# A change to a kernel

A Trainium2 kernel in Tile. Each change is traced through the code before it is run; then its result is given, and at the end why.

## The inputs

From the reference program:

~~~python
D_MODEL = 1024
BATCH = 1
SEQ = 512
DEPTH = 2
CHUNK = 64
Q_BLOCK = 128
ROPE_THETA = 10000.0
EPS = 1e-6
D_FF = 2816
N_BRANCH = 4
MIX_WIDTH = 512
DA_HEADS = 4
DA_QK_DIM = 64
DA_V_DIM = 128
GLA_HEADS = 4
GLA_DK = 64
GLA_DV = 128
GLA_GATE_RANK = 16
GLA_GATE_TAU = 16.0
SSD_HEADS = 8
SSD_HEAD_DIM = 64
SSD_GROUPS = 2
SSD_STATE = 128
SSD_CONV = 4
SSD_INNER = SSD_HEADS * SSD_HEAD_DIM
SSD_CONV_DIM = SSD_INNER + 2 * SSD_GROUPS * SSD_STATE
RW_HEADS = 8
RW_HEAD = 64
RW_DIM = RW_HEADS * RW_HEAD
RW_DECAY_RANK = 64
RW_A_RANK = 64
RW_GATE_RANK = 128
RW_DECAY_SCALE = 0.606531
RW_GN_EPS = 64e-5
DA_SIZES = (DA_HEADS * 2 * DA_QK_DIM, DA_HEADS * 2 * DA_QK_DIM, DA_HEADS * DA_V_DIM)
GLA_SIZES = (GLA_HEADS * GLA_DK, GLA_HEADS * GLA_DK, GLA_HEADS * GLA_DV, GLA_HEADS * GLA_DV, GLA_GATE_RANK)
SSD_SIZES = (SSD_INNER, SSD_CONV_DIM, SSD_HEADS)
RW_SIZES = (RW_DIM, RW_DIM, RW_DIM, RW_DECAY_RANK, RW_A_RANK, RW_GATE_RANK)
GATE_COLS = N_BRANCH * D_MODEL
~~~

The reference program's inputs, by name, type and shape:

~~~text
x: float32 [1, 512, 1024]
ffn1_norm: float32 [2, 1024]
ffn1_wg: float32 [2, 1024, 2816]
ffn1_wu: float32 [2, 1024, 2816]
ffn1_wd: float32 [2, 2816, 1024]
mix_norm: float32 [2, 1024]
w_in: float32 [2, 1024, 10520]
da_lambda_q1: float32 [2, 64]
da_lambda_k1: float32 [2, 64]
da_lambda_q2: float32 [2, 64]
da_lambda_k2: float32 [2, 64]
da_norm: float32 [2, 128]
gla_gate_w2: float32 [2, 16, 256]
gla_gate_b: float32 [2, 256]
gla_norm: float32 [2, 128]
ssd_conv_w: float32 [2, 4, 1024]
ssd_conv_b: float32 [2, 1024]
ssd_dt_bias: float32 [2, 8]
ssd_a_log: float32 [2, 8]
ssd_d: float32 [2, 8]
ssd_norm: float32 [2, 512]
rw_mu: float32 [2, 1792]
rw_w0: float32 [2, 512]
rw_w2: float32 [2, 64, 512]
rw_a0: float32 [2, 512]
rw_a2: float32 [2, 64, 512]
rw_g2: float32 [2, 128, 512]
rw_k_k: float32 [2, 512]
rw_k_a: float32 [2, 512]
rw_r_k: float32 [2, 512]
rw_norm_w: float32 [2, 512]
rw_norm_b: float32 [2, 512]
w_branch: float32 [2, 4, 512, 1024]
gate_b: float32 [2, 4, 1024]
w_out: float32 [2, 1024, 1024]
ffn2_norm: float32 [2, 1024]
ffn2_wg: float32 [2, 1024, 2816]
ffn2_wu: float32 [2, 1024, 2816]
ffn2_wd: float32 [2, 2816, 1024]
final_norm: float32 [1024]
~~~

## The kernel

This version passes the check below. Parts that the changes do not touch are left out, as marked.

~~~python
import math
from contextlib import ExitStack, contextmanager
from functools import partial
import numpy as np
import concourse.bass as bass
import concourse.tile as tile
from concourse import mybir
F32 = mybir.dt.float32
F32R = mybir.dt.float32r
I32 = mybir.dt.int32
AF = mybir.ActivationFunctionType
ALU = mybir.AluOpType
AX = mybir.AxisListType
PSUM = bass.MemoryType.PSUM
DRAM = bass.MemoryType.DRAM
L, S, D, F, NFT = 2, 512, 1024, 2816, 22
EPS = 1e-6
NG, NR = 19, 30
NORM_PRIO = 200
TAIL = 3
SLACK = (1.0, 2.0)
TAGS = (("os", "os", "rs", "rs"), ("oy", "oy", "pb", "pb"))
BANKS = {"pb": 2, "rs": 2, "os": 2, "oy": 2}
GN_EPS = 64e-5
DECAY = 0.606531
NT = 4
NC = 8
DA_Q, DA_K, DA_V = 0, 512, 1024
GLA_Q, GLA_K, GLA_V, GLA_OG, GLA_LR = 1536, 1792, 2048, 2560, 3072
SSD_Z, SSD_XBC, SSD_DT = 3088, 3600, 4624
RW_R, RW_K, RW_V, RW_WA, RW_G = 4632, 5144, 5656, 6168, 6296
GATES = 6424
FEAT = (
    [("rwa", RW_WA), ("rwg", RW_G)]
    + [(f"rw{n}{p}", o + 128 * p) for p in range(4) for n, o in (("r", RW_R), ("k", RW_K), ("v", RW_V))]
    + [("misc", None)]
    + [(f"gq{p}", GLA_Q + 128 * p) for p in range(2)]
    + [(f"gk{p}", GLA_K + 128 * p) for p in range(2)]
    + [(f"xbc{i}", SSD_XBC + 128 * i) for i in range(8)]
    + [(f"gate{i}", GATES + 128 * i) for i in range(32)]
)
FEAT_AT = {n: i for i, (n, _) in enumerate(FEAT)}
TOK = [("dq", DA_Q), ("dk", DA_K), ("dv", DA_V), ("gv", GLA_V), ("og", GLA_OG), ("z", SSD_Z)]
TOK_AT = {n: i for i, (n, _) in enumerate(TOK)}
PRM = {}
# ... lines 46 to 52 left out
NPRM = _n
ROW = {"dt_bias": (0, 8), "a_log": (8, 8), "ssd_d": (16, 8)}
NROW = 24
CST = {}
# ... lines 57 to 63 left out
NCST = _n
class Body:
    def __init__(self, tc, a, layers=L):
        self.tc, self.nc, self.a = tc, tc.nc, a
        self.layers = layers
    def tt(self, out, in0, in1, op, eng=None):
        return (eng or self.nc.vector).tensor_tensor(out=out, in0=in0, in1=in1, op=op)
    def mul(self, out, in0, in1, eng=None):
        return self.tt(out, in0, in1, ALU.mult, eng)
    def add(self, out, in0, in1, eng=None):
        return self.tt(out, in0, in1, ALU.add, eng)
    def sub(self, out, in0, in1, eng=None):
        return self.tt(out, in0, in1, ALU.subtract, eng)
    def ts(self, out, in0, s1, op0, s2=None, op1=None, eng=None):
        kw = {} if op1 is None else {"op1": op1}
        return (eng or self.nc.vector).tensor_scalar(out=out, in0=in0, scalar1=s1, scalar2=s2, op0=op0, **kw)
    def stt(self, out, in0, s, in1, op0, op1):
        return self.nc.vector.scalar_tensor_tensor(out=out, in0=in0, scalar=s, in1=in1, op0=op0, op1=op1)
    def act(self, out, in_, func, **kw):
        return self.nc.scalar.activation(out=out, in_=in_, func=func, **kw)
    def rsqrt(self, y, a, pool, tag):
        nc = self.nc
        shape = list(a.shape)
        t = pool.tile(shape, F32, tag=tag + "t", name=tag + "t")
# ... lines 88 to 93 left out
        for _ in range(3):
# ... lines 95 to 97 left out
    def rsqrt_neg_half(self, hm, pool):
        t = pool.tile([128, 1], F32, tag="nrt", bufs=4, name="nrt")
        y = pool.tile([128, 1], F32, tag="nry", bufs=4, name="nry")
        self.ts(t.bitcast(I32), hm.bitcast(I32), 1, ALU.logical_shift_right)
        self.ts(y.bitcast(I32), t.bitcast(I32), -1.0, ALU.mult, 1597463007.0 + 2.0**30 - 2.0**22, ALU.add)
        for _ in range(3):
            self.stt(t, y, hm[:, 0:1], y, ALU.mult, ALU.mult)
            self.stt(y, t, 1.5, y, ALU.add, ALU.mult)
        return y
    def keep(self, t):
        self.nc.gpsimd.memset(t, 1.0)
        self.nc.gpsimd.memset(t[:, 0:512:64], 0.0)
        return t
    @contextmanager
    def prio(self, d):
        self.tc.cur_priority += d
        yield
        self.tc.cur_priority -= d
    def chained(self, last, fn):
        if last is None:
            return fn()
        with self.tc.issue_after(last.ins):
            return fn()
    def unit(self, ap, lo="dve"):
        nc = self.nc
        raw = self.wp.tile([128, 1024], F32, tag="wraw", name="wraw")
        nc.sync.dma_start(out=raw, in_=ap)
        hi = self.wp.tile([128, 1024], F32R, tag="whi", name="whi")
        low = self.wp.tile([128, 1024], F32R, tag="wlo", name="wlo")
        nc.scalar.copy(hi, raw)
        eng = nc.gpsimd if lo == "pool" else nc.vector
        eng.tensor_tensor(out=low, in0=raw, in1=hi.bitcast(F32), op=ALU.subtract)
        return hi, low
    def mm3(self, ps, lh, ll, rh, rl, first, last):
        mm = self.nc.tensor.matmul
        mm(out=ps, lhsT=lh, rhs=rh, start=first, stop=False)
        mm(out=ps, lhsT=lh, rhs=rl, start=False, stop=False)
        return mm(out=ps, lhsT=ll, rhs=rh, start=False, stop=last)
    def feat(self, ap):
        hi, low = self.unit(ap)
        ps = self.small("pb")
        for k in range(8):
            c = slice(k * 128, (k + 1) * 128)
            self.mm3(ps, hi[:, c], low[:, c], self.xh[:, k, :], self.xl[:, k, :], k == 0, k == 7)
        return ps
    def feat2(self, aps):
        ws = [self.unit(ap, "pool") for ap in aps]
        pss = [self.small("pb") for _ in aps]
        last = None
        for h in range(2):
            n = slice(256 * h, 256 * h + 256)
            for (hi, low), ps in zip(ws, pss):
                for k in range(8):
                    c = slice(k * 128, (k + 1) * 128)
                    last = self.chained(last if k == 0 else None, lambda: self.mm3(
                        ps[:, n], hi[:, c], low[:, c], self.xh[:, k, n], self.xl[:, k, n], k == 0, k == 7))
        return pss
    def tok(self, units, lh, ll, tags=("pb", "pb", "oy", "oy"), tail=0):
        mm = self.nc.tensor.matmul
        pst = [self.small(t) for t in tags]
        nk = 2 * len(units)
        def one(t, k, hi, low):
            lt = slice(t * 128, (t + 1) * 128)
            c = slice((k % 2) * 512, (k % 2 + 1) * 512)
            mm(out=pst[t], lhsT=lh(k)[:, lt], rhs=hi[:, c], start=k == 0, stop=False)
            mm(out=pst[t], lhsT=lh(k)[:, lt], rhs=low[:, c], start=False, stop=False)
            mm(out=pst[t], lhsT=ll(k)[:, lt], rhs=hi[:, c], start=False, stop=k == nk - 1)
        n = len(units) - tail
        for u, ap in enumerate(units[:n]):
            w = self.unit(ap)
            for k in (2 * u, 2 * u + 1):
                for t in range(NT):
                    one(t, k, *w)
        ws = [self.unit(ap) for ap in units[n:]]
        for t in range(NT):
            for j, w in enumerate(ws):
                for k in (2 * (n + j), 2 * (n + j) + 1):
                    one(t, k, *w)
        return pst
    def small(self, name, shape=(128, 512)):
        return self.pp.tile(list(shape), F32, tag=name, bufs=BANKS[name], name=name)
    def gain_row(self, gain, pool):
        g = pool.tile([128, 1024], F32, tag="grow", bufs=1, name="grow")
        self.nc.sync.dma_start(out=g, in_=gain.partition_broadcast(128))
        return g
    def norm(self, *args, **kw):
        with self.prio(-NORM_PRIO):
            self.norm_(*args, **kw)
    def norm_(self, x, gain, pool, out=None, g=None):
        nc = self.nc
        if out is None:
            self.xh = self.xp.tile([128, 8, 512], F32R, tag="xh", name="xh")
            self.xl = self.xp.tile([128, 8, 512], F32R, tag="xl", name="xl")
        if g is None:
            g = self.gain_row(gain, pool)
        for t in range(NT):
            hm = [pool.tile([128, 1], F32, tag=f"hm{h}", bufs=4, name="hm") for h in range(2)]
            for h in range(2):
                junk = pool.tile([128, 512], F32, tag="junk", bufs=1, name="junk")
                ss = pool.tile([128, 1], F32, tag=f"ss{h}", bufs=4, name="ss")
                self.act(junk, x[t][h], AF.Square, accum_out=ss)
                self.ts(hm[h], ss, -0.5 / D, ALU.mult, hm[0][:, 0:1] if h else -0.5 * EPS, ALU.add)
            r = self.rsqrt_neg_half(hm[1], pool)
            xn = [pool.tile([128, 512], F32, tag="xn", bufs=6, name="xn") for _ in range(2)]
            for h in range(2):
# ... lines 203 to 209 left out
                o = (slice(None), slice(4 * h, 4 * h + 4), slice(t * 128, (t + 1) * 128))
                nc.scalar.copy(self.xh[o], ps)
                self.sub(self.xl[o], ps, self.xh[o].bitcast(F32))
    def store_x(self, x, dst):
        for t in range(NT):
            for h in range(2):
                self.nc.sync.dma_start(
                    out=dst[t * 128 : (t + 1) * 128, h * 512 : (h + 1) * 512], in_=x[t][h]
                )
    def load_x(self, src, pool, tag, tiles=range(NT)):
        x = []
        for t in tiles:
            row = []
            for h in range(2):
                v = pool.tile([128, 512], F32, tag=tag, bufs=8, name="x")
                self.nc.sync.dma_start(out=v, in_=src[t * 128 : (t + 1) * 128, h * 512 : (h + 1) * 512])
                row.append(v)
            x.append(row)
        return x
    def ffn(self, i, xsrc, xdst, gain, out=None):
        nc, tc, a = self.nc, self.tc, self.a
        with tc.tile_pool(name=f"ffn{i}", bufs=1, reuse_waits="tile") as fp:
            hh = fp.tile([128, NFT, 512], F32R, name="hh")
            hl = fp.tile([128, NFT, 512], F32R, name="hl")
            for f in range(NFT):
                if f == 0:
                    psg, psu = self.feat2([a["ffn_gu"][i, f, 0], a["ffn_gu"][i, f, 1]])
                else:
                    psg = self.feat(a["ffn_gu"][i, f, 0])
                    psu = self.feat(a["ffn_gu"][i, f, 1])
                s = fp.tile([128, 512], F32, tag="s", bufs=2, name="s")
                self.act(s, psg, AF.Silu)
                self.mul(s, s, psu)
                nc.scalar.copy(hh[:, f, :], s)
                self.sub(hl[:, f, :], s, hh[:, f, :].bitcast(F32))
            x = self.load_x(xsrc, fp, "x")
            for h in range(2):
                units = [a["ffn_d"][i, h, j] for j in range(11)]
                pst = self.tok(units, lambda k: hh[:, k, :], lambda k: hl[:, k, :], TAGS[h], tail=TAIL * h)
                for t in range(NT):
                    self.stt(x[t][h], pst[t], 0.5, x[t][h], ALU.mult, ALU.add)
            if xdst is not None:
                self.store_x(x, xdst)
            self.norm(x, gain, fp, out)
    def p(self, name, i=0, n=1):
        o = PRM[name][0] + i
        return self.prm[:, o : o + n]
    def c(self, name):
        o, w = CST[name]
        return self.cst[:, o : o + w]
    def row(self, name):
        o, w = ROW[name]
        return self.rows[:, o : o + w]
    def mix(self, l, xsrc, xdst, gain):
        nc, tc, a = self.nc, self.tc, self.a
        self.l = l
        self.wf = lambda n: a["win_f"][l, FEAT_AT[n]]
        self.wt = lambda n: [a["win_t"][l, TOK_AT[n], u] for u in range(4)]
        with tc.tile_pool(name=f"mc{l}", bufs=1, reuse_waits="tile") as cp:
            self.cp = cp
            self.cst = cp.tile([128, 1152], F32, name="cst")[:, 0:NCST]
            nc.sync.dma_start(out=self.cst, in_=a["cst"])
            self.prm = cp.tile([128, NPRM], F32, name="prm")
            nc.sync.dma_start(out=self.prm, in_=a["prm"][l])
            self.rows = cp.tile([128, 32], F32, name="rows")[:, 0:NROW]
            nc.sync.dma_start(out=self.rows, in_=a["rows"][l].partition_broadcast(128))
            self.lor = cp.tile([128, 1280], F32, name="lor")
            nc.sync.dma_start(out=self.lor, in_=a["lor"][l])
            self.gtbd, self.bones = (cp.tile([128, 128], F32R, name=n) for n in ("gtbd", "bones"))
            nc.scalar.copy(self.gtbd, self.c("gtbd"))
            nc.scalar.copy(self.bones, self.c("bones"))
            yd = self.dp.tile([4, 128, 4, 512], F32, tag="yd", name="yd")
            gd = self.dp.tile([32, 128, 512], F32, tag="gd", name="gd")
            self.acc, self.done = None, set()
            with ExitStack() as es:
                with tc.tile_pool(name=f"mg{l}", bufs=NG, side="right", reuse_waits="tile") as gp:
                    self.gp = gp
                    self.cotrace([self.first(yd[3]), self.others(yd)], self.filler(yd, gd, es))
                    gp.tile([128, 120], F32, bufs=1, name="fill")
                yp = es.enter_context(tc.tile_pool(name=f"my{l}", bufs=1, side="right", reuse_waits="tile"))
                x = self.load_x(xsrc, yp, "x")
                acc = []
                for _ in self.merge(2, self.yc, gd, yp, acc):
                    pass
                for h in range(2):
                    units = [a["wout"][l, h, u] for u in range(4)]
                    pst = self.tok(units, lambda k: acc[k // 4][0][:, k % 4, :], lambda k: acc[k // 4][1][:, k % 4, :],
                                   TAGS[h], tail=TAIL * h)
                    for t in range(NT):
                        self.add(x[t][h], pst[t], x[t][h])
                self.store_x(x, xdst)
                self.norm(x, gain, yp)
                yp.tile([128, 56], F32, name="fill")
                cp.tile([128, 24], F32, name="fill")
    def first(self, ydst):
        with self.tc.tile_pool(name=f"mr{self.l}", bufs=1, reuse_waits="tile") as rp:
            self.rp = rp
            yield from self.rwkv(ydst)
        self.done.add(3)
    def others(self, yd):
        yield from self.diff_attn(yd[0])
        self.done.add(0)
        yield from self.gla(yd[1])
        self.done.add(1)
        yield from self.ssd()
        self.done.add(2)
    def filler(self, yd, gd, es):
        order = (0, 3, 1, 2)
        ys = {}
        def load(m):
            if not ys:
                self.mp = es.enter_context(self.tc.tile_pool(name=f"mm{self.l}", bufs=1, reuse_waits="tile"))
            ys[m] = self.y_split()
            y = self.mp.tile([128, 4, 512], F32, tag="y", name="y")
            self.nc.sync.dma_start(out=y, in_=yd[m])
            for k in range(4):
                self.nc.scalar.copy(ys[m][0][:, k], y[:, k])
                self.sub(ys[m][1][:, k], y[:, k], ys[m][0][:, k].bitcast(F32))
        for m in order:
            for d in range(8):
                if not ys and {0, 3} <= self.done:
                    load(0)
                self.gate(gd, m * 8 + d)
                yield True
        for n, m in enumerate(order[:3]):
            while not {0, 3, m} <= self.done:
                yield False
            if m not in ys:
                load(m)
            for u, _ in enumerate(self.merge(m, ys[m], gd)):
                nxt = order[n + 1]
                if u == 0 and nxt in self.done and nxt != 2:
                    load(nxt)
                yield True
    def y_split(self):
        return [self.mp.tile([128, 4, 512], F32R, tag=t, bufs=2, name=t) for t in ("yh", "yl")]
    def gate(self, gd, i):
        ps = self.feat(self.wf(f"gate{i}"))
        sg = self.cp.tile([128, 512], F32, tag="sg", bufs=2, name="sg")
        self.act(sg, ps, AF.Sigmoid, bias=self.p("gate_b", i))
        self.nc.sync.dma_start(out=gd[i], in_=sg)
    def cotrace(self, streams, filler):
        pe = 0.0
        ready = [[0.0, i, s] for i, s in enumerate(streams)]
        while ready:
            ready.sort(key=lambda z: z[:2])
            cur = ready[0]
            if cur[0] > pe and next(filler, False):
                pe += 5.2
                continue
            cost = next(cur[2], None)
            if cost is None:
                ready.remove(cur)
                continue
            start = max(cur[0], pe) if cost[0] > 3 else cur[0]
            pe = max(pe, cur[0]) + cost[0]
            cur[0] = start + cost[0] + cost[1] * SLACK[cur[1]]
        for f in filler:
            assert f
    def g2(self, shape=(128, 512), dt=F32, name="g"):
        return self.gp.tile(list(shape), dt, tag="g", name=name)
    def merge(self, m, ys, gd, lp=None, outs=None):
        nc, a, mp = self.nc, self.a, self.mp
        yh, yl = ys
        first = self.acc is None
        if first:
            self.acc = []
        acc = self.acc
        for u in range(4):
            hi, low = self.unit(a["wbr"][self.l, m, u])
            pss = []
            if outs is not None and u == 0:
                pss = [self.small("pb") for _ in range(2)]
                last = None
                for n in (slice(0, 384), slice(384, 512)):
                    for d2, ps in enumerate(pss):
                        for k in range(4):
                            c = slice((d2 * 4 + k) * 128, (d2 * 4 + k + 1) * 128)
                            last = self.chained(last if k == 0 else None, lambda: self.mm3(
                                ps[:, n], hi[:, c], low[:, c], yh[:, k, n], yl[:, k, n], k == 0, k == 3))
            for d2 in range(2):
                d = 2 * u + d2
                sg = mp.tile([128, 512], F32, tag="msg", bufs=6, name="msg")
                nc.sync.dma_start(out=sg, in_=gd[m * 8 + d])
                ps = pss[d2] if pss else self.small("pb")
                for k in range(4) if not pss else ():
                    c = slice((d2 * 4 + k) * 128, (d2 * 4 + k + 1) * 128)
                    self.mm3(ps, hi[:, c], low[:, c], yh[:, k, :], yl[:, k, :], k == 0, k == 3)
                if first:
                    t = mp.tile([128, 512], F32, tag="acc", bufs=8, name="acc")
                    self.mul(t, sg, ps)
                    acc.append(t)
                    continue
                self.mul(sg, sg, ps)
                self.add(acc[d], acc[d], sg)
                if outs is not None:
                    if d % 4 == 0:
                        outs.append([lp.tile([128, 4, 512], F32R, name=n) for n in ("ah", "al")] if d else self.y_split())
                    nc.scalar.copy(outs[-1][0][:, d % 4, :], acc[d])
                    self.sub(outs[-1][1][:, d % 4, :], acc[d], outs[-1][0][:, d % 4, :].bitcast(F32))
            yield 5.2, 0
    def rwkv(self, ydst):
        nc, a, rp = self.nc, self.a, self.rp
        mm = nc.tensor.matmul
        def r2(shape=(128, 512), name="r"):
            return rp.tile(list(shape), F32, tag="r", bufs=NR, name=name)
        def sm(shape, tag, bufs=2):
            return rp.tile(list(shape), F32, tag=tag, bufs=bufs, name=tag)
        mu = self.p("mu", 0, 14)
        omu = rp.tile([128, 14], F32, name="omu")
# ... lines 420 to 423 left out
        def shifted(name, i, ps=None):
            if ps is None:
                ps = self.feat(self.wf(name))
            t = r2(name="sh")
            self.act(t, ps, AF.Identity, scale=mu[:, i : i + 1])
            o = r2(name=name)
            self.act(o[:, 0:1], ps[:, 0:1], AF.Identity, scale=omu[:, i : i + 1])
            self.stt(o[:, 1:512], ps[:, 1:512], omu[:, i : i + 1], t[:, 0:511], ALU.mult, ALU.add)
            return o
        pw, pg = self.feat2([self.wf("rwa"), self.wf("rwg")])
        wa = shifted("rwa", 12, pw)
        self.act(wa[0:64, :], wa[0:64, :], AF.Tanh)
# ... lines 436 to 439 left out
        for ph in range(2):
# ... lines 441 to 444 left out
            nd = self.dp.tile([64, 32, 32], F32, tag="nd", name="nd")
            for pl in range(2):
# ... lines 447 to 509 left out
                qh, ql = (rp.tile([128, 512], F32R, tag="r", bufs=NR, name=n) for n in ("qh", "ql"))
# ... lines 511 to 608 left out
            xd = self.dp.tile([96, 32, 32], F32, tag="xdi", name="xdi")
# ... lines 610 to 645 left out
            yield 1.5, 6.56
            def flip(yc, t):
                ts_ = slice(t * 128, (t + 1) * 128)
                pt = self.small("rs", (128, 2, 2, 64))
                for pl in range(2):
                    for j2 in range(2):
                        for h in range(2):
                            hp = slice(64 * h, 64 * h + 64)
                            mm(out=pt[hp, pl, j2, :], lhsT=yc[hp, j2, pl, :], rhs=self.ident[hp, hp], start=True, stop=True)
                    if t == 0:
                        yo[pl] = r2(name="yo")
                    self.stt(yo[pl][:, ts_], pt[:, pl].rearrange("p j t -> p (j t)"), self.p("nw", 2 * ph + pl),
                             bv[pl][:, ts_], ALU.mult, ALU.add)
            state, late = None, None
            for c in range(NC):
# ... lines 661 to 679 left out
                if c < NC - 1:
# ... lines 681 to 684 left out
                    if c:
                        for pl in range(2):
                            self.stt(new[:, pl, :], step[:, 2, pl, :], fac[:, pl, c : c + 1], sf[:, pl, :], ALU.mult, ALU.add)
                    else:
                        self.mul(new, step[:, 2], fc)
                for pl, h, hp in heads:
# ... lines 691 to 700 left out
                if j2 == 0:
                    yc = r2((128, 2, 2, 64), name="yc")
                mean = sm((128, 2), "mean")
                nc.vector.tensor_reduce(out=mean, in_=step[:, 3], axis=AX.X, op=ALU.add)
                self.ts(mean, mean, -1.0 / 64, ALU.mult)
                self.add(yc[:, j2], step[:, 3], mean.unsqueeze(2).to_broadcast([128, 2, 64]))
                if late is not None:
                    late()
                    late = None
                    yield 0.4, 1.62
                if j2 == 1:
                    y3 = yc.rearrange("p a b v -> p (a b) v")
                    y2 = r2((128, 4, 64), name="y2")
                    self.act(y2, y3, AF.Square)
# ... lines 715 to 719 left out
                    self.mul(y3, y3, rv.unsqueeze(2).to_broadcast([128, 4, 64]))
                    late = partial(flip, yc, c // 2)
            late()
            yield 0.4, 1
# ... lines 724 to 730 left out
    def diff_attn(self, ydst):
# ... lines 732 to 734 left out
        lam_init = 0.8 - 0.6 * math.exp(-0.3 * self.l)
        lam = self.g2((128, 256), name="lam")
        nc.sync.dma_start(out=lam, in_=self.a["lam"][self.l].partition_broadcast(128))
        lt = self.g2((128, 2, 64), name="lt")
        for j in range(2):
            self.mul(lt[:, j, :], lam[:, 128 * j : 128 * j + 64], lam[:, 128 * j + 64 : 128 * j + 128])
        ls = dp.tile([128, 2], F32, name="ls")
        nc.vector.tensor_reduce(out=ls, in_=lt, axis=AX.X, op=ALU.add)
        self.act(ls, ls, AF.Exp)
        nlam = dp.tile([128, 1], F32, name="nlam")
        self.sub(nlam, ls[:, 1:2], ls[:, 0:1])
        self.ts(nlam, nlam, -lam_init, ALU.add)
        gda = dp.tile([128, 1], F32, name="gda")
# ... lines 748 to 752 left out
        def rope(ps, t, sc, sink):
            b = self.g2((128, 8, 2, 32), name="ropeb")
            o = self.g2((128, 16, 32), name="ropeo")
            c16 = cos[:, t : t + 1, :].to_broadcast([128, 16, 32])
            s8 = sin[:, t : t + 1, :].to_broadcast([128, 8, 32])
            p4 = ps.rearrange("p (h s f) -> p h s f", h=8, s=2)
            self.stt(o, ps.rearrange("p (h f) -> p h f", h=16), sc, c16, ALU.mult, ALU.mult)
            self.stt(b[:, :, 0, :], p4[:, :, 1, :], -sc, s8, ALU.mult, ALU.mult)
            self.stt(b[:, :, 1, :], p4[:, :, 0, :], sc, s8, ALU.mult, ALU.mult)
            of = o.rearrange("p h f -> p (h f)")
            self.add(of, of, b.rearrange("p h s f -> p (h s f)"))
            pt = self.small("os", (128, 4, 128))
            for h in range(4):
                nc.tensor.transpose(pt[:, h, :], of[:, h * 128 : (h + 1) * 128], self.ident)
            if isinstance(sink, list):
                for h in range(4):
                    nc.scalar.copy(sink[h][:, t * 128 : (t + 1) * 128], pt[:, h, :])
            else:
                nc.scalar.copy(sink, pt)
        xs = (lambda k: self.xh[:, k, :], lambda k: self.xl[:, k, :])
        pk = self.tok(self.wt("dk"), *xs)
        kT = [self.g2(name="kT") for _ in range(4)]
        yield 20.8, 0.378
        for t in range(NT):
            rope(pk[t], t, 1.0, kT)
            yield 0.4, 0.735
        pq = self.tok(self.wt("dq"), *xs)
        yield 20.8, 0.16
        for t in range(NT):
            q = self.g2((128, 4, 128), name="qT")
            rope(pq[t], t, 0.125, q)
            qT.append(q)
            yield 0.4, 3
        pv = self.tok(self.wt("dv"), *xs)
        v = []
        for t in range(NT):
            vt = self.g2(name="dv")
            nc.scalar.copy(vt, pv[t])
            v.append(vt)
        yield 20.8, 0.702
        for qb in range(NT):
            n = (qb + 1) * 128
            o = self.g2((128, 4, 128), name="dao")
            for h in range(4):
                pr, l2 = [], dp.tile([128, 2], F32, tag="l2", bufs=2, name="l2")
                sc = [self.small("oy") for _ in range(2)]
                for c in range(2):
                    cp_ = slice(64 * c, 64 * c + 64)
                    mm(out=sc[c][:, 0:n], lhsT=qT[qb][cp_, h, :], rhs=kT[h][cp_, 0:n], start=True, stop=True)
                for c, s in enumerate(sc):
                    nc.vector.memset(s[0:64, n - 64 : n], -3.0e38)
                    mx = dp.tile([128, 1], F32, tag="mx", bufs=4, name="mx")
                    nc.vector.tensor_reduce(out=mx, in_=s[:, 0:n], axis=AX.X, op=ALU.max, negate=True)
                    e = self.g2(name="dap")
                    self.act(e[:, 0:n], s[:, 0:n], AF.Exp, bias=mx[:, 0:1], accum_out=l2[:, c : c + 1])
                    pr.append(e)
                r2 = dp.tile([128, 2], F32, tag="r2", bufs=2, name="r2")
                nc.vector.reciprocal(r2, l2)
# ... lines 811 to 816 left out
                at = pr[1].rearrange("p (k q) -> p k q", k=4)
                nc.scalar.copy(at[:, 0 : qb + 1, :], pt[:, 0 : qb + 1, :])
                po = self.small("os", (128, 128))
                last = None
# ... lines 821 to 824 left out
                yield 0.6 + 0.4 * qb, 2 + 0.7 * qb
            sq = self.g2((128, 4, 128), name="dasq")
            self.act(sq, o, AF.Square)
            ss = dp.tile([128, 4], F32, tag="das", bufs=2, name="das")
            nc.vector.tensor_reduce(out=ss, in_=sq, axis=AX.X, op=ALU.add)
            self.ts(ss, ss, 1.0 / 128, ALU.mult, EPS, ALU.add)
            rs = dp.tile([128, 4], F32, tag="dar", bufs=2, name="dar")
# ... lines 832 to 839 left out
    def softplus_neg_abs(self, x, e, u):
        self.act(e, x, AF.Exp, scale=-1.0)
        self.act(x, e, AF.Ln, bias=1.0)
        self.ts(u, e, 1.0, ALU.add)
        self.stt(u, u, 1.0, e, ALU.subtract, ALU.subtract)
        self.act(e, x, AF.Exp, scale=-1.0)
        self.mul(u, u, e)
        self.sub(x, x, u)
    def gla(self, ydst):
        nc, cp = self.nc, self.cp
        mm = nc.tensor.matmul
        xs = (lambda k: self.xh[:, k, :], lambda k: self.xl[:, k, :])
        pm = self.feat(self.wf("misc"))
        misc = self.g2(name="misc")
        nc.scalar.copy(misc[0:64, :], pm[0:64, :])
        pd = self.small("os", (128, 4, 8))
        for t in range(NT):
            nc.tensor.transpose(pd[:, t, :], misc[32:40, t * 128 : (t + 1) * 128], self.ident[32:40, 32:40])
        dx = cp.tile([128, 4, 8], F32, name="dx")
        self.add(dx, pd, self.row("dt_bias").unsqueeze(1).to_broadcast([128, 4, 8]))
        dm = cp.tile([128, 4, 8], F32, name="dm")
        self.ts(dm, dx, 0.0, ALU.max)
        de = cp.tile([128, 4, 8], F32, name="de")
        du = cp.tile([128, 4, 8], F32, name="du")
# ... lines 864 to 870 left out
        for p in range(2):
            px = self.small("os")
            mm(out=px, lhsT=gw2[:, p * 128 : (p + 1) * 128], rhs=misc[0:16, :], start=True, stop=True)
            ax, e, u, mn = (self.g2(name=n) for n in ("ax", "e", "u", "mn"))
            self.act(ax, px, AF.Abs, bias=self.p("gla_b", p))
            self.ts(mn, px, self.p("gla_b", p), ALU.add, 0.0, ALU.min)
            self.softplus_neg_abs(ax, e, u)
            self.sub(mn, mn, ax)
            g = ax
            nc.vector.tensor_tensor_scan(out=g, data0=self.keep(u), data1=mn, initial=0.0, op0=ALU.mult, op1=ALU.add)
            g3 = g.rearrange("p (c t) -> p c t", c=NC)
            yield 0.9, 2.92
            d = cp.tile([128, NC], F32, tag=f"gdec{p}", name="gdec")
            self.act(d, g3[:, :, 63], AF.Exp, scale=1.0 / 16)
            dec.append(d)
            self.sub(
                u.rearrange("p (c t) -> p c t", c=NC), g3, g3[:, :, 32:33].to_broadcast([128, NC, 64])
            )
            self.act(e, u, AF.Exp, scale=1.0 / 16)
            self.act(u, u, AF.Exp, scale=-1.0 / 16)
            pq = self.feat(self.wf(f"gq{p}"))
            self.stt(e, pq, 0.125, e, ALU.mult, ALU.mult)
            self.act(mn, g, AF.Exp, scale=1.0 / 16)
            pk = self.feat(self.wf(f"gk{p}"))
            self.mul(u, u, pk)
            k2 = self.g2(name="k2")
            self.sub(
                k2.rearrange("p (c t) -> p c t", c=NC), g3[:, :, 63:64].to_broadcast([128, NC, 64]), g3
            )
            self.act(k2, k2, AF.Exp, scale=1.0 / 16)
            self.mul(k2, k2, pk)
            yield 10.4, 3.4
            pt = self.small("os", (128, 4, 128))
            for t in range(NT):
                nc.tensor.transpose(pt[:, t, :], k2[:, t * 128 : (t + 1) * 128], self.ident)
            kdt = g.rearrange("p (c f) -> p c f", c=NC)
            pa = self.small("os", (128, 8, 64))
            for h in range(2):
                hp, vp = slice(64 * h, 64 * h + 64), slice(64 - 64 * h, 128 - 64 * h)
                for j in range(2):
                    nc.scalar.copy(kdt[vp, j::2, :], pt[64 * j : 64 * j + 64, :, hp])
                for c in range(NC):
                    cs = slice(c * 64, c * 64 + 64)
                    mm(out=pa[vp, c, :], lhsT=u[hp, cs], rhs=e[hp, cs], start=True, stop=True)
            kd.append(kdt)
            for h in range(2):
                hp, vp = slice(64 * h, 64 * h + 64), slice(64 - 64 * h, 128 - 64 * h)
                w = self.g2((128, 8, 64), name="lq")
                self.stt(w[hp], pq[hp].rearrange("p (c t) -> p c t", c=NC), 0.125,
                         mn[hp].rearrange("p (c t) -> p c t", c=NC), ALU.mult, ALU.mult)
                self.mul(w[vp], pa[vp], self.c("tri")[vp].unsqueeze(1).to_broadcast([64, 8, 64]))
                lq.append(w)
            yield 1.5, 2.8
        pv = self.tok(self.wt("gv"), *xs)
        rv = [self.g2((128, 4, 128), name="rv") for _ in range(NC)]
        for h in range(2):
            hp, vp = slice(64 * h, 64 * h + 64), slice(64 - 64 * h, 128 - 64 * h)
            nc.gpsimd.memset(rv[0][hp, h::2, :], 0.0)
            for c in range(NC):
                nc.scalar.copy(
                    rv[c][vp, h::2, :],
                    pv[c // 2].rearrange("p (a v) -> p a v", a=4)[64 * (c % 2) : 64 * (c % 2) + 64, h::2, :],
# ... lines 933 to 936 left out
        for t in range(NT):
            s = self.g2(name="og")
            self.act(s, po[t], AF.Sigmoid)
            self.mul(s, s, po[t])
            og.append(s)
        yield 20.8, 0
        for t in range(NT):
            n = 2 if t < NT - 1 else 1
            pk = self.small("os", (128, 2, 2, 128))
            for j in range(n):
                for q in range(4):
                    p, h = q // 2, q % 2
                    hp, vp = slice(64 * h, 64 * h + 64), slice(64 - 64 * h, 128 - 64 * h)
                    c = 2 * t + j
                    mm(out=pk[hp, j, p, :], lhsT=kd[p][vp, c, :], rhs=rv[c][vp, q, :], start=True, stop=True)
            for j in range(n):
                c = 2 * t + j
                for q in range(4):
                    p, h = q // 2, q % 2
                    hp = slice(64 * h, 64 * h + 64)
                    if c == 0:
                        nc.vector.tensor_copy(rv[1][hp, q, :], pk[hp, j, p, :])
                    else:
                        self.stt(rv[c + 1][hp, q, :], rv[c][hp, q, :], dec[p][hp, c : c + 1], pk[hp, j, p, :], ALU.mult, ALU.add)
            psy = self.small("oy", (128, 4, 128))
            for q in range(4):
                for j in range(2):
                    c = 2 * t + j
                    mm(out=psy[64 * j : 64 * j + 64, q, :], lhsT=lq[q][:, c, :], rhs=rv[c][:, q, :], start=True, stop=True)
            sq = self.g2((128, 4, 128), name="gsq")
            y3 = psy
            self.act(sq, y3, AF.Square)
            ss = cp.tile([128, 4], F32, tag="gs", bufs=2, name="gs")
            nc.vector.tensor_reduce(out=ss, in_=sq, axis=AX.X, op=ALU.add)
            self.ts(ss, ss, 1.0 / 128, ALU.mult, EPS, ALU.add)
            rs = cp.tile([128, 4], F32, tag="gr", bufs=2, name="gr")
# ... lines 973 to 982 left out
    def ssd(self):
# ... lines 984 to 987 left out
        na = cp.tile([128, 8], F32, name="na")
        self.act(na, self.row("a_log"), AF.Exp)
        da = cp.tile([128, 4, 8], F32, name="da")
        self.stt(da.rearrange("p t h -> p t h"), dt, -1.0, na.unsqueeze(1).to_broadcast([128, 4, 8]), ALU.mult, ALU.mult)
        das = [cp.tile([128, 4, 8], F32R, name=n) for n in ("dah", "dal")]
        nc.scalar.copy(das[0], da)
        self.sub(das[1], da, das[0].bitcast(F32))
        pe = self.small("os", (128, 128))
# ... lines 996 to 998 left out
            for j in range(2):
                c = 2 * t + j
                mm(out=pe[:, 64 + c * 8 : 72 + c * 8], lhsT=self.c("ones2")[:, j * 128 : j * 128 + 128], rhs=da[:, t, :],
                   start=True, stop=True)
        ex = cp.tile([128, 128], F32, name="ex")
        self.act(ex, pe, AF.Exp)
        ea = ex[:, 0:32].rearrange("p (t h) -> p t h", t=4)
        de = ex[:, 32:64].rearrange("p (t h) -> p t h", t=4)
        dc = ex[:, 64:128].rearrange("p (c h) -> p c h", c=8)
        yield 3, 1
        f = []
        for i in range(8):
            ps = self.feat(self.wf(f"xbc{i}"))
            o = self.g2(name="conv")
            w = lambda k: self.p("conv_w", k * 8 + i)
            self.act(o, ps, AF.Identity, scale=w(3), bias=self.p("conv_b", i))
            for k in range(3):
                s = 3 - k
                self.stt(o[:, s:512], ps[:, 0 : 512 - s], w(k), o[:, s:512], ALU.mult, ALU.add)
            sg = self.g2(name="csg")
            self.act(sg, o, AF.Sigmoid)
            self.mul(o, o, sg, nc.gpsimd)
            f.append(o)
            yield 5.2, 0
        xf, bf, cf = f[0:4], f[4:6], f[6:8]
# ... lines 1024 to 1030 left out
        for g in range(2):
            pb = self.small("os", (128, 4, 128))
            for t in range(NT):
                nc.tensor.transpose(pb[:, t, :], bf[g][:, t * 128 : (t + 1) * 128], self.ident)
            bt = self.g2((128, 4, 128), name="bt")
            nc.scalar.copy(bt, pb)
            bts.append(bt)
        sc = self.g2((128, 4, 2, 64), name="sc")
        self.mul(
            sc.rearrange("p t g i -> p (t g) i"), psc.rearrange("p t g i -> p (t g) i"),
# ... lines 1041 to 1045 left out
        for t in range(NT):
            sz = self.g2(name="sz")
            self.act(sz, pz[t], AF.Sigmoid)
            self.mul(sz, sz, pz[t])
            szs.append(sz)
        yield 20.8, 0
        state = None
        for t in range(NT):
# ... lines 1054 to 1057 left out
            p8 = px.rearrange("p k f -> p (k f)").rearrange("p (h f) -> p h f", h=8)
            xc = self.g2((128, 8, 64), name="xc")
            self.mul(xc, p8, dt[:, t, :].unsqueeze(2).to_broadcast([128, 8, 64]))
            xd = self.g2((128, 8, 64), name="xd")
            self.mul(xd, p8, self.row("ssd_d").unsqueeze(2).to_broadcast([128, 8, 64]))
            pl = self.small("os", (128, 512))
            for j in range(2):
                rr = self.g2((128, 8, 64), F32R, name="rr")
                self.mul(
                    rr, das[j][:, t, :].unsqueeze(2).to_broadcast([128, 8, 64]),
                    self.c("tri").unsqueeze(1).to_broadcast([128, 8, 64]), nc.vector if j else nc.gpsimd,
                )
                mm(out=pl, lhsT=self.gtbd, rhs=rr.rearrange("p h i -> p (h i)"), start=j == 0, stop=j == 1)
            xe = self.g2((128, 8, 64), name="xe")
            lm = self.g2((128, 8, 64), name="lm")
            self.act(lm.rearrange("p h i -> p (h i)"), pl, AF.Exp)
            self.mul(xe, xc, de[:, t, :].unsqueeze(2).to_broadcast([128, 8, 64]))
# ... lines 1075 to 1083 left out
            self.add(yi, py1, xd)
            phs = [self.small("oy", (128, 8, 64)) for _ in range(2 if t < NT - 1 else 1)]
            last = None
            for g in range(2):
# ... lines 1088 to 1091 left out
                        rhs=xe[b, 4 * g : 4 * g + 4, :].rearrange("p h f -> p (h f)"), start=True, stop=True))
            states = [state]
            for j, ph in enumerate(phs):
                c = 2 * t + j
                new = self.g2((128, 8, 64), name="hs")
                if c == 0:
                    nc.scalar.copy(new, ph)
                else:
                    self.mul(new, state, dc[:, c, :].unsqueeze(2).to_broadcast([128, 8, 64]), nc.gpsimd)
                    self.add(new, new, ph)
                state = new
                states.append(new)
            py2 = self.small("os", (128, 8, 64))
            last = None
            for g in range(2):
                for j in (1, 0):
                    if states[j] is not None:
                        cs = slice((2 * t + j) * 64, (2 * t + j) * 64 + 64)
                        last = self.chained(last, lambda: mm(out=py2[64 * j : 64 * j + 64, 4 * g : 4 * g + 4, :].rearrange("p h f -> p (h f)"), lhsT=cf[g][:, cs],
                           rhs=states[j][:, 4 * g : 4 * g + 4, :].rearrange("p h f -> p (h f)"), start=True, stop=True))
            lo = 64 if t == 0 else 0
            t2 = lm
            self.mul(t2[lo:], py2[lo:], ea[lo:, t, :].unsqueeze(2).to_broadcast([128 - lo, 8, 64]))
            self.add(yi[lo:], yi[lo:], t2[lo:])
            yield 4, 3
            yf = yi.rearrange("p h f -> p (h f)")
            sz = szs[t]
            self.mul(yf, yf, sz)
            ss = cp.tile([128, 2], F32, tag="ssn", bufs=2, name="ssn")
            for g in range(2):
                self.act(sz[:, g * 256 : g * 256 + 256], yf[:, g * 256 : g * 256 + 256], AF.Square, accum_out=ss[:, g : g + 1])
            self.ts(ss, ss, 1.0 / 256, ALU.mult, EPS, ALU.add)
            rs = cp.tile([128, 2], F32, tag="ssr", bufs=2, name="ssr")
            self.rsqrt(rs, ss, cp, "sd")
            for g in range(2):
                self.ts(yf[:, g * 256 : g * 256 + 256], yf[:, g * 256 : g * 256 + 256], rs[:, g : g + 1], ALU.mult)
            pt = self.small("os", (128, 4, 128))
# ... lines 1129 to 1132 left out
            if t == 0:
                self.yc = self.y_split()
            o = (slice(None), slice(None), slice(t * 128, (t + 1) * 128))
            nc.scalar.copy(self.yc[0][o], s3)
            self.sub(self.yc[1][o], s3, self.yc[0][o].bitcast(F32))
            yield 0.4, 1.28
    def run(self):
        nc, tc, a = self.nc, self.tc, self.a
        with ExitStack() as es:
            ep = lambda **k: es.enter_context(tc.tile_pool(**k))
            kp = ep(name="const", bufs=1)
            kp.tile([128, 96], F32, name="fill")
            self.wp = ep(name="w", bufs=3)
            self.xp = ep(name="xt", bufs=1)
            self.pp = ep(name="psum", bufs=1, space=PSUM)
            self.dp = ep(name="dram", bufs=2, space=DRAM)
            self.ident = kp.tile([128, 128], F32, name="ident")
            with tc.tile_pool(name="x0", bufs=1, reuse_waits="tile") as p0:
                x = self.load_x(a["x"], p0, "x", range(0, 1))
                g = self.gain_row(a["nrm"][0], p0)
                nc.sync.dma_start(out=self.ident, in_=a["ident"])
                x += self.load_x(a["x"], p0, "x", range(1, NT))
                self.norm(x, None, p0, g=g)
            src = a["x"]
            for l in range(self.layers):
                xa = self.dp.tile([512, 1024], F32, tag="xd", name="xa")
                self.ffn(2 * l, src, xa, a["nrm"][3 * l + 1])
                xb = self.dp.tile([512, 1024], F32, tag="xd", name="xb")
                self.mix(l, xa, xb, a["nrm"][3 * l + 2])
                if l < L - 1:
                    xc = self.dp.tile([512, 1024], F32, tag="xd", name="xc")
                    self.ffn(2 * l + 1, xb, xc, a["nrm"][3 * l + 3])
                    src = xc
                else:
                    self.ffn(2 * l + 1, xb, None, a["nrm"][6], a["out"])
def constants():
    f = np.float32
    c = np.zeros((128, NCST), f)
    def put(name, v):
        o, w = CST[name]
        c[:, o : o + w] = np.asarray(v, f).reshape(128, w)
# ... lines 1174 to 1194 left out
def layout(inp):
# ... lines 1196 to 1198 left out
    def cols(w):
        n = w.shape[1] // 128
        return w.reshape(8, 128, n, 128).transpose(2, 1, 0, 3).reshape(n, 128, 1024)
    def rows(w):
        nk, n = w.shape[0] // 128, w.shape[1] // 512
        return w.reshape(nk // 2, 2, 128, n, 512).transpose(3, 0, 2, 1, 4).reshape(n, nk // 2, 128, 1024)
    gu, dn, wf, wt, wb, wo, nrm, prm, row, lam, lor = ([] for _ in range(11))
    for l in range(L):
        for k in (1, 2):
            gu.append(np.stack([cols(g[f"ffn{k}_wg"][l]), cols(g[f"ffn{k}_wu"][l])], 1))
            dn.append(rows(g[f"ffn{k}_wd"][l]))
        w = g["w_in"][l]
        misc = np.zeros((1024, 128), f)
        misc[:, 0:16] = w[:, GLA_LR : GLA_LR + 16]
        misc[:, 32:40] = w[:, SSD_DT : SSD_DT + 8]
        wf.append(np.concatenate([cols(misc if o is None else w[:, o : o + 128]) for _, o in FEAT]))
        wt.append(np.concatenate([rows(w[:, o : o + 512]) for _, o in TOK]))
        b = g["w_branch"][l].reshape(4, 4, 128, 4, 2, 128).transpose(0, 3, 2, 4, 1, 5)
        wb.append(b.reshape(4, 4, 128, 1024))
        wo.append(rows(g["w_out"][l]))
        nrm += [g["ffn1_norm"][l], g["mix_norm"][l], g["ffn2_norm"][l]]
        pm = np.zeros((128, NPRM), f)
        def put(name, v):
            o, n = PRM[name]
            pm[:, o : o + n] = np.asarray(v).reshape(n, 128).T
# ... lines 1224 to 1246 left out
def kernel(**inputs):
# ... lines 1248 to 1252 left out
    for name, v in arrays.items():
        feeds[f"in_{name}"] = v
        aps[name] = nc.dram_tensor(f"in_{name}", v.shape, mybir.dt.from_np(v.dtype), kind="ExternalInput").ap()
    aps["out"] = nc.dram_tensor("out", (S, D), F32, kind="ExternalOutput").ap()
# ... lines 1257 to 1261 left out
~~~

## The check

Each version is built for the chip and then run in the instruction-level simulator with its race detector on. The run must end, and the outputs must be finite and agree with the reference within bounds. A version can fail by a data race, a semaphore race, a deadlock, NaN or inf, wrong values, a read of memory that it has not written, or a refusal by the build. The simulator fills memory that was never written with NaN and refuses most reads of bytes that still belong to an earlier tile. Tile gives a tile its slot at its first write; tiles of one tag take their slots in the order in which the code first writes them, while other ready work may be reordered; a deadlock over slots is found when the kernel is built.

## Change 1, to the kernel above

~~~diff
--- before.py
+++ after.py
@@ -133,9 +133,9 @@
         mm(out=ps, lhsT=lh, rhs=rh, start=first, stop=False)
         mm(out=ps, lhsT=lh, rhs=rl, start=False, stop=False)
         return mm(out=ps, lhsT=ll, rhs=rh, start=False, stop=last)
-    def feat(self, ap):
+    def feat(self, ap, tag="pb"):
         hi, low = self.unit(ap)
-        ps = self.small("pb")
+        ps = self.small(tag)
         for k in range(8):
             c = slice(k * 128, (k + 1) * 128)
             self.mm3(ps, hi[:, c], low[:, c], self.xh[:, k, :], self.xl[:, k, :], k == 0, k == 7)
@@ -289,7 +289,7 @@
                 yp = es.enter_context(tc.tile_pool(name=f"my{l}", bufs=1, side="right", reuse_waits="tile"))
                 x = self.load_x(xsrc, yp, "x")
                 acc = []
-                for _ in self.merge(2, self.yc, gd, yp, acc):
+                for _ in self.merge(2, self.yc, gd, acc):
                     pass
                 for h in range(2):
                     units = [a["wout"][l, h, u] for u in range(4)]
@@ -342,7 +342,7 @@
                     load(nxt)
                 yield True
     def y_split(self):
-        return [self.mp.tile([128, 4, 512], F32R, tag=t, bufs=2, name=t) for t in ("yh", "yl")]
+        return [self.mp.tile([128, 4, 512], F32R, tag=t, bufs=3, name=t) for t in ("yh", "yl")]
     def gate(self, gd, i):
         ps = self.feat(self.wf(f"gate{i}"))
         sg = self.cp.tile([128, 512], F32, tag="sg", bufs=2, name="sg")
@@ -368,7 +368,7 @@
             assert f
     def g2(self, shape=(128, 512), dt=F32, name="g"):
         return self.gp.tile(list(shape), dt, tag="g", name=name)
-    def merge(self, m, ys, gd, lp=None, outs=None):
+    def merge(self, m, ys, gd, outs=None):
         nc, a, mp = self.nc, self.a, self.mp
         yh, yl = ys
         first = self.acc is None
@@ -389,7 +389,7 @@
                                 ps[:, n], hi[:, c], low[:, c], yh[:, k, n], yl[:, k, n], k == 0, k == 3))
             for d2 in range(2):
                 d = 2 * u + d2
-                sg = mp.tile([128, 512], F32, tag="msg", bufs=6, name="msg")
+                sg = mp.tile([128, 512], F32, tag="msg", bufs=5, name="msg")
                 nc.sync.dma_start(out=sg, in_=gd[m * 8 + d])
                 ps = pss[d2] if pss else self.small("pb")
                 for k in range(4) if not pss else ():
@@ -404,7 +404,7 @@
                 self.add(acc[d], acc[d], sg)
                 if outs is not None:
                     if d % 4 == 0:
-                        outs.append([lp.tile([128, 4, 512], F32R, name=n) for n in ("ah", "al")] if d else self.y_split())
+                        outs.append(self.y_split())
                     nc.scalar.copy(outs[-1][0][:, d % 4, :], acc[d])
                     self.sub(outs[-1][1][:, d % 4, :], acc[d], outs[-1][0][:, d % 4, :].bitcast(F32))
             yield 5.2, 0
@@ -769,15 +769,23 @@
                     nc.scalar.copy(sink[h][:, t * 128 : (t + 1) * 128], pt[:, h, :])
             else:
                 nc.scalar.copy(sink, pt)
+        def freed(pst):
+            for t in range(2):
+                o = self.g2(name="tk")
+                nc.scalar.copy(o, pst[t])
+                pst[t] = o
+            return pst
         xs = (lambda k: self.xh[:, k, :], lambda k: self.xl[:, k, :])
         pk = self.tok(self.wt("dk"), *xs)
         kT = [self.g2(name="kT") for _ in range(4)]
         yield 20.8, 0.378
+        pk = freed(pk)
         for t in range(NT):
             rope(pk[t], t, 1.0, kT)
             yield 0.4, 0.735
         pq = self.tok(self.wt("dq"), *xs)
         yield 20.8, 0.16
+        pq = freed(pq)
         for t in range(NT):
             q = self.g2((128, 4, 128), name="qT")
             rope(pq[t], t, 0.125, q)
@@ -888,10 +896,10 @@
             )
             self.act(e, u, AF.Exp, scale=1.0 / 16)
             self.act(u, u, AF.Exp, scale=-1.0 / 16)
-            pq = self.feat(self.wf(f"gq{p}"))
+            pq = self.feat(self.wf(f"gq{p}"), "oy")
             self.stt(e, pq, 0.125, e, ALU.mult, ALU.mult)
             self.act(mn, g, AF.Exp, scale=1.0 / 16)
-            pk = self.feat(self.wf(f"gk{p}"))
+            pk = self.feat(self.wf(f"gk{p}"), "oy")
             self.mul(u, u, pk)
             k2 = self.g2(name="k2")
             self.sub(
@@ -1008,7 +1016,7 @@
         yield 3, 1
         f = []
         for i in range(8):
-            ps = self.feat(self.wf(f"xbc{i}"))
+            ps = self.feat(self.wf(f"xbc{i}"), "oy")
             o = self.g2(name="conv")
             w = lambda k: self.p("conv_w", k * 8 + i)
             self.act(o, ps, AF.Identity, scale=w(3), bias=self.p("conv_b", i))
@@ -1101,6 +1109,7 @@
                     self.add(new, new, ph)
                 state = new
                 states.append(new)
+            yield 2.5, 2
             py2 = self.small("os", (128, 8, 64))
             last = None
             for g in range(2):
@@ -1113,7 +1122,7 @@
             t2 = lm
             self.mul(t2[lo:], py2[lo:], ea[lo:, t, :].unsqueeze(2).to_broadcast([128 - lo, 8, 64]))
             self.add(yi[lo:], yi[lo:], t2[lo:])
-            yield 4, 3
+            yield 1.5, 2
             yf = yi.rearrange("p h f -> p (h f)")
             sz = szs[t]
             self.mul(yf, yf, sz)
~~~

### Trace

1. Hunks in order.
 - `feat` gains `tag="pb"` and calls `self.small(tag)`: PSUM tag choice.
 - `mix` calls `self.merge(2, self.yc, gd, acc)`: one argument fewer.
 - `y_split`: tags `yh` and `yl` go from 2 to 3 buffers, 8192 B per partition each.
 - `merge` loses `lp`.
 - `msg` goes from 6 to 5 buffers of 2048 B.
 - `outs.append(self.y_split())` replaces the `ah`/`al` tiles of pool `my`.
 - `diff_attn` gains `freed`: two `g` tiles named `tk` per call, copied from `pst[0]` and `pst[1]`, used for `pk` and `pq`.
 - `gla`: `gq` and `gk` features use `oy`. `ssd`: `xbc` features use `oy`.
 - `ssd` gets `yield 2.5, 2` before `py2`, and `yield 4, 3` becomes `yield 1.5, 2`.

2. Signatures. The filler calls `self.merge(m, ys[m], gd)`, so `outs` is None there. `mix` passes `acc = []` fourth, which now binds to `outs`. The test is `outs is not None`, so an empty list still counts. `feat2`, `gate` and the `rwkv` calls omit the tag and keep `pb`. Every printed call matches.

3. Rotation of `yh`/`yl` with three slots. Does any tile get a slot whose owner is read later than the new writer can wait? Take first the order of first writes y0, y3, y1, yc, then A (d = 0) and B (d = 4).
 - y0 takes s0, y3 s1, y1 s2.
 - yc takes s0, once the matmuls of merge 0 have read y0.
 - A takes s1 after merge 3, and B takes s2 after merge 1.
 During merge 2 the live set is yc, A, B: three of three. B waits only for merge 1, which does not depend on merge 2's outputs. After B, the `wout` `tok` reads A and B and no further `y_split` occurs in the layer.

4. Could `ssd` write yc before the filler loads y1, or even y3? With y0 s0, y3 s1, yc s2: y1 takes s0 after merge 0, A takes s1 after merge 3, B takes s0 after merge 1. With y0 s0, yc s1, y3 s2: y1 takes s0, A s2, B s0. In each order only yc must outlast merges 0, 3 and 1, leaving two slots for the loads. The accumulator order is 0, 3, 1, 2, so every awaited merge precedes the waiting write. No cycle.

5. Does `self.mp` exist when `ssd` reaches `self.yc = self.y_split()`? It is set in `load` by the filler. The cotrace costs of `others` are unchanged up to the `ssd` time loop, since the new `tk` copies add no yield. In that loop the t = 0 charge before `y_split` goes from (4, 3) to (2.5, 2) plus (1.5, 2): PE cost 4 as before, slack 4·2.0 rather than 3·2.0. The stream reaches `y_split` later on its own clock, so the filler has at least as much room to open the pool. The new tuple has two elements, as `cost[0]` and `cost[1]` require.

6. Space while `mm` and `mg` coexist. `mm` after: `yh`+`yl` 2·3·8192 = 49152, `y` 8192, `msg` 10240, `acc` 16384, total 83968 (69632 before). `mg`: 19·2048 + 480 = 39392. Sum 123360.
 The tail phase before the change held `mm` 69632 plus `my`: x 16384, `grow` 4096, `junk` 2048, `xn` 12288, `ah`/`al` 16384, fill 224 and small statistics of at least 96: 51520. Sum 121152. So the new peak is about 2208 B above a peak known to fit, less whatever padding the statistics carry.
 The new tail is 83968 + 35136 = 119104, which is lower.

7. Absolute total. Long-lived: `const` 384 + 512 = 896, `w` 3·3·4096 = 36864, `xt` 2·16384 = 32768, together 70528. `mc`: `cst` 4608, `rows` 128, `lor` 5120, `gtbd`/`bones` 1024, `sg` 4096, giving 14976. Of the printed small tiles, `dx`, `dm`, `de`, `du` take 512, `gdec` 64, `gs`/`gr` 64, `na` 32, `da` 128, `dah`/`dal` 256, `ex` 512, `ssn`/`ssr` 32, fill 96, giving 1696 before padding. That makes 70528 + 16672 + 123360 = 210560.
 The Trainium skill's SBUF page gives about 208 KiB usable. That leaves about 2,270 B for `prm`, the other small tiles and padding. The width of `PRM` is left out; the printed uses (`mu` 14, `gate_b` 32, `conv_w` 32, `conv_b` 8, `gla_b` 2, `nw` 4) come to 92 columns, 368 B, so even twice that leaves over 1 KiB. The sum fits on printed lines, narrowly.

8. `freed`. `nc.scalar.copy(o, pst[t])` reads a full [128, 512] PSUM bank into SBUF, which ScalarE may do. `pst` is the list that `tok` returns, so replacing entries 0 and 1 is valid. In `rope`, `ps.rearrange` now acts on an SBUF tile of the same shape, and the `stt` calls read two SBUF inputs both starting at partition 0, so the quadrant hang of the Vector page does not arise. `freed` precedes the rope that reads `tk`, so the bytes are written.

9. `g` slots. For dk: `lam`, `lt`, two `tk`, `ropeo` and `ropeb` of one or two trips, four `kT`: at most 12 of 19. The `kT` objects are created earlier but first written in `rope(pk[0])`, after `tk`. For dq: `kT` 4, `tk` 2, `qT` up to 4, rope tiles 4: 14. `tk1` ends at rope t = 1 and nothing holds it longer. The `v` stage has 12 lasting tiles. No cycle over slots.

10. `oy` in `gla`. Two banks: for p = 0, `pq` takes one and `pk` the other. `pk` ends at `self.mul(k2, k2, pk)`; `pq` ends at the `lq` `stt`. Between them only `os` is allocated here (`pt`, `pa`). Does `lq` depend on a later `oy` tile? Its inputs are `pq`, `mn`, `pa` and the constant `tri`, so no. For p = 1 the banks are taken after those releases, and `tok("gv")` takes `oy` after p = 1. The yield inside lets the filler in, but `gate` and `merge` use `pb`. Printed `rwkv` lines name `rs` and `pb`.

11. `oy` in `ssd`. Each `xbc` tile is read by `act` and three `stt`, then released; eight trips alternate two banks. Later `phs` takes one or two `oy` and is consumed into `hs` tiles before the next t. Shapes are [128, 512] fp32, one bank. The accumulation starts at `k == 0` with the whole bank to itself, so written bits are cleared as for `pb`.

12. `msg` with five buffers: each `sg` is consumed within its own d by the multiply and add, in the paired u = 0 case too. The yield moved before `py2` changes only tracing order; `states` and `lm` are generator locals that survive it.

13. Weighing. No ordering or value fault appears; arithmetic is unchanged apart from exact fp32 copies. The riskiest new access is B's write into the third `yh`/`yl` slot, closed by merge 1 preceding merge 2. The residual risk is the SBUF total in step 7, with roughly 1 to 2 KiB spare. The forecast is a pass.

Verdict before the run: it passes the check (chance of passing: 82 in 100).

### Result

The version passed the check. It also gave the right result on a Trainium2 chip.

## Why change 1 passed

A near version was refused by the build:

~~~text
ValueError: Not enough space for pool "mm0" with 84 kb per partition, max_allocated=0 in MemoryType.SB. There was 83 kb per partition left
  Pool allocated at kernel.py:321
  line 1267, in kernel: Body(tc, aps).run()
  line 1150, in run: with ExitStack() as es:
~~~

From that version to this one:

~~~diff
--- before.py
+++ after.py
@@ -290,5 +290,5 @@
                 x = self.load_x(xsrc, yp, "x")
                 acc = []
-                for _ in self.merge(2, self.yc, gd, yp, acc):
+                for _ in self.merge(2, self.yc, gd, acc):
                     pass
                 for h in range(2):
@@ -369,5 +369,5 @@
     def g2(self, shape=(128, 512), dt=F32, name="g"):
         return self.gp.tile(list(shape), dt, tag="g", name=name)
-    def merge(self, m, ys, gd, lp=None, outs=None):
+    def merge(self, m, ys, gd, outs=None):
         nc, a, mp = self.nc, self.a, self.mp
         yh, yl = ys
@@ -390,5 +390,5 @@
             for d2 in range(2):
                 d = 2 * u + d2
-                sg = mp.tile([128, 512], F32, tag="msg", bufs=6, name="msg")
+                sg = mp.tile([128, 512], F32, tag="msg", bufs=5, name="msg")
                 nc.sync.dma_start(out=sg, in_=gd[m * 8 + d])
                 ps = pss[d2] if pss else self.small("pb")
@@ -405,5 +405,5 @@
                 if outs is not None:
                     if d % 4 == 0:
-                        outs.append([lp.tile([128, 4, 512], F32R, name=n) for n in ("ah", "al")] if d else self.y_split())
+                        outs.append(self.y_split())
                     nc.scalar.copy(outs[-1][0][:, d % 4, :], acc[d])
                     self.sub(outs[-1][1][:, d % 4, :], acc[d], outs[-1][0][:, d % 4, :].bitcast(F32))
~~~

The tightest place is SBUF when pool `mm0` opens beside `mg0`. The third `yh`/`yl` buffer raises `y_split` to 2·3·8192 = 49152 B. With `y` 8192 and `acc` 16384, the `msg` line decides the rest.

In the near version `bufs=6` gives 12288 B, so `mm` needs 86016 B, exactly the message's 84 kb, against "83 kb per partition left". Here `bufs=5` gives 10240 B, 83968 B in all: 82 KiB, which fits. The rule, that a pool opens only if all its slots fit in what is left, comes from the message; the sizes come from the code. Five buffers suffice because each `sg` is consumed by the multiply and add of its own `d`.

`outs.append(self.y_split())` is the second saving. It drops `ah`/`al`, 16384 B of pool `my`. By the printed sizes the near version's tail, 86016 + 51520 B over long-lived tiles of about 87200 B, would exceed 208 KiB as well; not run, since `mm0` was refused first.

The second half of `outs` now takes a third `yh`/`yl` slot. In the orders that steps 3 and 4 list it waits only for merge 1 to finish reading, and the order `(0, 3, 1, 2)` puts merge 1 before merge 2, so no slot cycle forms.

The trace in hindsight. Steps 6 and 7 decided it: `mm` at 83968 B and a narrow but positive remainder, which the message confirms by leaving about 1 KiB over 82. Step 5 is false where it says "The stream reaches `y_split` later on its own clock": `start = max(cur[0], pe) if cost[0] > 3 else cur[0]` lifted the old charge of 4 up to `pe`, while 2.5 and 1.5 are not lifted, so the stream can arrive earlier despite 2 more of slack. The pass settles that `self.mp` existed by then. Step 7 guessed the width of `prm`, and step 9 counted `g` slots with lines of `diff_attn` left out; the pass settles both.

To carry over. When a change adds a buffer to a large tag, add up every pool that is open at the same moment in bytes, and check that the sum still fits. When tiles move onto that tag, check that each slot's previous reader comes before the writer that waits.
